# A change to a kernel

A Trainium2 kernel in raw Bass. Each change is traced through the code before it is run; then its result is given, and at the end why.

## The inputs

From the reference program:

~~~python
D_MODEL = 1024
BATCH = 1
SEQ = 512
DEPTH = 2
DEC_BATCH = 8
DEC_SEQ = 16
PAST_LEN = 512
CHUNK = 64
N_EVEN = (DEPTH + 1) // 2
N_ODD = DEPTH // 2
HEAD_DIM = 64
MIX_WIDTH = D_MODEL
FOX_WIDTH = MIX_WIDTH // 2
FOX_HEADS = FOX_WIDTH // HEAD_DIM
RW_WIDTH = MIX_WIDTH - FOX_WIDTH
RW_HEADS = RW_WIDTH // HEAD_DIM
W_LORA = 64
A_LORA = 64
G_LORA = 128
FOX_COLS = 3 * FOX_WIDTH + FOX_HEADS
RW_OFF_W = 3 * RW_WIDTH
RW_OFF_A = RW_OFF_W + W_LORA
RW_OFF_G = RW_OFF_A + A_LORA
RW_COLS = RW_OFF_G + G_LORA
EVEN_IN = FOX_COLS + RW_COLS
Q_BLOCK = 128
GM_CHUNK = 128
GM_GROUPS = 8
GM_WIDTH = D_MODEL
GM_GDIM = GM_WIDTH // GM_GROUPS
D_FF = 2816
FFN_RES_SCALE = 0.5
RMS_EPS = 1e-6
LN_EPS = 1e-5
GN_EPS = 64e-5
kernel_name = 'fox_rwkv7_gmlp_streaming_step'
~~~

The reference program's inputs, by name, type and shape:

~~~text
x_prompt: float32 [1, 512, 1024]
x_sample: float32 [8, 16, 1024]
cache_fox_k: float32 [1, 8, 512, 8, 64]
cache_fox_v: float32 [1, 8, 512, 8, 64]
cache_fox_logf: float32 [1, 8, 512, 8]
state_rwkv: float32 [1, 8, 8, 64, 64]
state_rwkv_shift: float32 [1, 8, 1, 1792]
norm_g: float32 [2, 6, 1024]
ffn_w_in: float32 [2, 2, 1024, 5632]
ffn_w_out: float32 [2, 2, 2816, 1024]
even_w_in: float32 [1, 1024, 3336]
fox_bf: float32 [1, 8]
rw_mu: float32 [1, 1792]
rw_w0: float32 [1, 512]
rw_w2: float32 [1, 64, 512]
rw_a0: float32 [1, 512]
rw_a2: float32 [1, 64, 512]
rw_g2: float32 [1, 128, 512]
rw_kk: float32 [1, 512]
rw_ka: float32 [1, 512]
rw_rk: float32 [1, 8, 64]
rw_ln_g: float32 [1, 512]
rw_ln_b: float32 [1, 512]
even_w_out: float32 [1, 1024, 1024]
gm_w_in: float32 [1, 1024, 2048]
gm_ln_g: float32 [1, 1024]
gm_ln_b: float32 [1, 1024]
gm_w_s: float32 [1, 8, 128, 128]
gm_b_s: float32 [1, 8, 128]
gm_w_out: float32 [1, 1024, 1024]
~~~

## The kernel

This version passes the check below. Parts that the changes do not touch are left out, as marked.

~~~python
import math
from contextlib import ExitStack
import concourse.bass as bass
from concourse import mybir
F32 = mybir.dt.float32
F32R = mybir.dt.float32r
ALU = mybir.AluOpType
ACT = mybir.ActivationFunctionType
AX = mybir.AxisListType.X
P = 128
D = 1024
KD = D // P
SEQ = 512
NSEQ, NEW = 8, 16
TT = SEQ // P + NSEQ * NEW // P
TOK = TT * P
# ... lines 17 to 21 left out
FOXH, HEAD = 8, 64
FOXW = FOXH * HEAD
# ... lines 24 to 29 left out
TURN_BANKS = (6, 0, 6, 4, 6)
TURN_AT = ((0, 7), (1, 5))
RING = TAIL = 7
# ... lines 33 to 40 stand in the diff
        out[name] = slice(at, at + n)
        at += n
    return out, at
ATT_AT, ATT_N = columns(ATT)
# ... lines 45 to 92 left out
def before(stage, what):
    total = 0
    for name, counts in STAGES.items():
        if name == stage:
            return total
        total += counts[what]
    raise KeyError(stage)
def build(nc, io):
    ctx = ExitStack()
    with ctx:
        def sb(name, shape, dt=F32):
            return ctx.enter_context(nc.sbuf_tensor(name, shape, dt))
        def sem(name):
            return ctx.enter_context(nc.semaphore(name))
# ... lines 107 to 116 left out
        norm_buf = sb("norm_buf", [P, 4 * D])
        g_post, g_pre = norm_buf[:, 0:D], norm_buf[:, D:2 * D]
        squares = [norm_buf[:, 2 * D:3 * D], norm_buf[:, 3 * D:4 * D]]
        xn_buf = sb("xn_buf", [P, 2 * D])
        xn = [xn_buf[:, 0:D], xn_buf[:, D:2 * D]]
        stat = sb("stat", [P, 8, TT])
        ident = sb("ident", [P, P])
# ... lines 124 to 134 left out
        with ExitStack() as even:
# ... lines 136 to 139 left out
            logf = eb("logf", [P, TT, FOXH])
            with ExitStack() as fox:
                def fb(name, shape, dt=F32):
                    return fox.enter_context(nc.sbuf_tensor(name, shape, dt))
                qk = fb("qk", [P, 8, TOK])
                vtok = fb("vtok", [P, TT, FOXW])
                att_const = fb("att_const", [P, ATT_N])
                rmax, nmax = fb("rmax", [P, 8]), fb("nmax", [P, 8])
                esum, rsum = fb("esum", [P, 8]), fb("rsum", [P, 8])
                f_raw = fb("f_raw", [P, KD, FOXH])
                f_hi = fb("f_hi", [P, KD, FOXH], F32R)
                f_lo = fb("f_lo", [P, KD, FOXH], F32R)
# ... lines 152 to 161 stand in the diff
                rw_const = wb("rw_const", [P, RWC_N])
                par = wb("par", [P, 34])
                shift = wb("shift", [P, NSEQ * 14])
# ... lines 165 to 175 left out
        with ExitStack() as odd:
            def ob(name, shape):
                return odd.enter_context(nc.sbuf_tensor(name, shape, F32))
            u_cols = ob("u_cols", [P, KD, TOK])
            ws, ws_t = ob("ws", [P, KD, P]), ob("ws_t", [P, KD, P])
            ws_new, ws_new_t = ob("ws_new", [P, KD, P]), ob("ws_new_t", [P, KD, P])
            ln_g, ln_b = ob("ln_g", [P, D]), ob("ln_b", [P, D])
# ... lines 183 to 193 stand in the diff
        c_rows = norm_buf[:, :].rearrange("p (h c) -> p h c", c=SEQ)
# ... lines 195 to 206 stand in the diff
        def level_mask(lv):
            return rwc["levels"][:, (lv - 1) * P:lv * P]
        par_rows, shift_rows = rows_raw[0:34, 0:P], rows_raw[0:NSEQ * 14, P:2 * P]
        t0, t1, t2, t3, t4, t5, t6, t7, t8, t9 = (yflat[:, 512 * i:512 * i + 512] for i in range(10))
        gram = yflat[:, 0:4096].rearrange("p (h c) -> p h c", h=8)
        t_inv = yflat[:, 4096:5120]
# ... lines 213 to 224 left out
        ps = ctx.enter_context(nc.psum_tensor("ps", [P, 8, 512], F32))
        s_x = [sem(f"x{t}_loaded") for t in range(TT)]
# ... lines 227 to 231 left out
        s_pair_read = [sem("gate_read"), sem("up_read")]
# ... lines 233 to 247 left out
        s_xnew = sem("x_updated")
# ... lines 249 to 251 left out
        s_alo = sem("act_lo_written")
        s_store, s_rsp = sem("y_stored"), sem("prompt_state_stored")
# ... lines 254 to 260 stand in the diff
            "scores", "scores_with_bias", "exponentials", "row_sum_inverse", "sum_diagonals"))
        s_pt, s_pta, s_ptd, s_o, s_oh, s_ol = (sem(n) for n in (
            "prob_turned", "prob_t_by_act", "prob_t_by_dve", "fox_out", "fox_hi", "fox_lo"))
        s_rwc, s_par, s_st = sem("rw_loaded"), sem("rw_parameters"), sem("states_loaded")
        s_rwd, s_rwa, s_rwe, s_rwp = (sem(f"rw_{n}_steps") for n in ("dve", "act", "pe", "pool"))
        s_gm, s_ws0, s_wt, s_wt_read = (sem(n) for n in (
            "spatial_loaded", "ws_new_cleared", "spatial_turned", "spatial_read"))
# ... lines 268 to 283 stand in the diff
        def halves(buf, k):
            if isinstance(k, int):
                return buf[:, k, :].rearrange("p (a b) -> p a b", a=2)
            return buf[:, bass.ds(k, 1), :].rearrange("p o (a b) -> p (o a) b", a=2)
# ... lines 288 to 291 left out
        def sp_row(sp, i, base, half_base, src):
            sp.wait_ge(s_row_lo, base + i + 1)
            sp.dma_start(row_raw[i % 2][:, :], src).then_inc(s_row_raw[i % 2], 16)
        def act_split_pair(act, c, n):
            act.wait_ge(s_pair_raw[c], (n + 1) * 16)
            act.wait_ge(s_pair_mm[c], n + 1)
            act.activation(pair_hi[c][:, :, :], pair_raw[c][:, :, :], ACT.Copy).then_inc(s_pair_hi[c], 1)
# ... lines 299 to 304 left out
        def act_split_row(act, i, base, half_base):
            n = ring(base)
            act.wait_ge(s_row_raw[i % 2], (half_base + i // 2 + 1) * 16)
            if base + i >= n:
                act.wait_ge(s_row_mm, base + max(0, i - n + 1))
            act.activation(row_hi[i % n][:, :], row_raw[i % 2][:, :], ACT.Copy).then_inc(s_row_hi, 1)
        def dve_split_row(dve, i, base):
            n = ring(base)
            dve.wait_ge(s_row_hi, base + i + 1)
            dve.tensor_tensor(row_lo[i % n][:, :], row_raw[i % 2][:, :], row_hi[i % n][:, :].bitcast(F32),
                              ALU.subtract).then_inc(s_row_lo, 1)
        def pe_pair(pe, n):
            for c in range(2):
                pe.wait_ge(s_pair_lo[c], n + 2)
                pe.wait_ge(s_pair_read[c], n + 1)
# ... lines 320 to 327 left out
        def pe_first_pair(pe, n, m=None):
            for c in range(2):
                pe.wait_ge(s_pair_lo[c], n + 2)
                pe.wait_ge(s_pair_read[c], n + 1)
# ... lines 332 to 348 left out
        def pe_rows(pe, kt, groups, base, group_base, left_hi, left_lo, left_ready, m=None):
            def products(g, k, t):
                i, bank = g * kt + k, (ODD_BANKS if g % 2 else EVEN_BANKS)[t]
                n = ring(base)
                for w, a in ((row_hi, left_hi), (row_hi, left_lo), (row_lo, left_hi)):
                    mm = pe.matmul(ps[:, bank, :], a[:, k, t * P:(t + 1) * P], w[i % n][:, :],
                                   start=(k == 0 and w is row_hi and a is left_hi),
                                   stop=(k == kt - 1 and w is row_lo))
                if t == TT - 1:
                    mm.then_inc(s_row_mm, 1)
                elif k == kt - 1:
                    mm.then_inc(s_out, 1)
            for g in range(groups):
                by_row = kt - TAIL if m is not None and g == groups - 1 else kt
                for k in range(by_row):
                    pe.wait_ge(s_row_lo, base + g * kt + k + 3)
# ... lines 365 to 372 left out
                if by_row < kt:
                    for t in range(TT):
                        for k in range(by_row, kt):
                            if t == 0:
                                pe.wait_ge(s_row_lo, base + g * kt + k + 3)
# ... lines 378 to 382 left out
        def wait_output(eng, g, t, kt, base, group_base):
            if t < TT - 1:
                eng.wait_ge(s_out, (group_base + g) * (TT - 1) + t + 1)
            else:
                eng.wait_ge(s_row_mm, base + (g + 1) * kt)
        def splits_and_outputs(kt, groups, split, evict, last=True):
# ... lines 389 to 509 left out
        def act_root_ahead(act, m, s):
# ... lines 511 to 520 left out
            act.activation(stat[:, 4, s:s + 1], stat[:, 3, s:s + 1], ACT.Sqrt, bias=eps[:, 0:1],
                           scale=1 / D).then_inc(s_rt[1], 1)
# ... lines 523 to 537 left out
        def act_norm(act, m, scale, groups):
            first = 10 * (m - 1)
            for s in range(TT):
# ... lines 541 to 549 left out
                act.activation(stat[:, 1, s:s + 1], stat[:, 6, s:s + 1], ACT.Sqrt, bias=stat[:, 7, s:s + 1],
                               scale=1 / D / scale ** 2).then_inc(s_rt[0], 1)
# ... lines 552 to 640 left out
        NQ, NQK, NRW = 2, 4, 7
# ... lines 642 to 679 left out
        def act_even_in(act):
# ... lines 681 to 701 left out
            act.activation(f_tmp[:, :, :], logf[:, :, :], ACT.Abs).then_inc(s_fa, 1)
            act.wait_ge(s_fa, 1)
            act.activation(f_tmp[:, :, :], f_tmp[:, :, :], ACT.Exp, scale=-1.0).then_inc(s_fa, 1)
            act.wait_ge(s_fa, 2)
            act.activation(f_tmp[:, :, :], f_tmp[:, :, :], ACT.Ln, bias=1.0).then_inc(s_fa, 1)
        def dve_even_in(dve):
# ... lines 708 to 712 left out
            def tile(n, dst, last, scale=None):
# ... lines 714 to 716 left out
                if scale is None:
                    dve.tensor_copy(dst, wide(2)).then_inc(s_pair_read[1], 1)
                else:
                    dve.tensor_scalar(dst, wide(2), scale, None, ALU.mult).then_inc(s_pair_read[1], 1)
# ... lines 721 to 732 left out
            dve.tensor_copy(f_rows.rearrange("p (a b) -> p a b", a=2), ps[0:FOXH, 6:8, 0:HALF]).then_inc(s_f_read, 1)
# ... lines 734 to 739 left out
            for t in range(TT):
                wait_output(dve, 0, t, KD, r0, g0)
                dve.tensor_copy(vtok[:, t, :], ps[:, EVEN_BANKS[t], :]).then_inc(s_evict, 1)
            dve.wait_ge(s_fa, 3)
            dve.wait_ge(s_z, 1)
            dve.scalar_tensor_tensor(out=logf[:, :, :], in0=logf[:, :, :], scalar=0.0, in1=f_tmp[:, :, :],
                                     op0=ALU.min, op1=ALU.subtract).then_inc(s_logf, 1)
# ... lines 747 to 760 left out
        def dve_even_outputs(dve):
            dve.wait_ge(s_pair_read[0], before("even_in", 0) + NQK + NRW + 1)
            dve.wait_ge(s_pair_read[1], before("even_in", 0) + NQK + NRW + 1)
            dve.tensor_copy(last_cols[:, :, 0:1], rw[:, :, SEQ:SEQ + 1]).then_inc(s_last, 1)
# ... lines 765 to 774 left out
        def sp_even_outputs(sp):
            sp.wait_ge(s_evict, (before("even_in", 2) + 1) * TT + 1)
# ... lines 777 to 784 left out
            sp.wait_ge(s_logf, 1)
            store(sp, io["fl_p"][0, 0].rearrange("(t p) h -> p t h", p=P), logf[:, 0:4, :])
            store(sp, io["fl_s"][0].rearrange("s t h -> (s t) h"), logf[:, 4, :])
        def pe_prompt_c(pe):
            pe.wait_ge(s_att_const, 16)
            pe.wait_ge(s_logf, 1)
            pe.wait_ge(s_kt_read, TT + 2)
            for t in range(4):
                mm = pe.matmul(ps[0:FOXH, 1, t * P:SEQ], logf[:, t, :], tri_ones[:, 0:SEQ - t * P],
                               start=(t == 0), stop=(t == 3))
# ... lines 795 to 801 stand in the diff
        def pe_prompt_rows(pe):
# ... lines 803 to 809 stand in the diff
                act.activation(c_rows[:, h, :], ps[:, h, :], ACT.Copy).then_inc(s_cra, 1)
        PSTEPS = 16
# ... lines 812 to 814 left out
        def act_prompt(act):
            def exponentials(n):
                p, qt, kl, b = pstep(n)
                for h in range(2):
# ... lines 819 to 821 left out
                    act.activation(prob[n % 2][h][:, 0:kl], prob[n % 2][h][:, 0:kl], ACT.Exp,
                                   bias=nmax[:, b + h:b + h + 1], scale=-1.0,
                                   accum_out=esum[:, b + h:b + h + 1]).then_inc(s_ex, 1)
            exponentials(0)
            for n in range(PSTEPS + 1):
# ... lines 827 to 833 left out
                if n < PSTEPS:
# ... lines 835 to 838 left out
                    act.activation(prob_t[0][:, 0:kl], ps[:, 4, 0:kl], ACT.Copy).then_inc(s_pta, 1)
        def dve_prompt(dve):
            def biased(n):
                p, qt, kl, b = pstep(n)
                for h in range(2):
# ... lines 844 to 846 left out
                    dve.tensor_tensor_reduce(out=prob[n % 2][h][:, 0:kl], in0=ps[:, b + h, 0:kl],
                                             in1=c_rows[:, 2 * p + h, 0:kl], scale=1.0, scalar=3e38,
                                             op0=ALU.add, op1=ALU.min,
                                             accum_out=nmax[:, b + h:b + h + 1]).then_inc(s_bs, 1)
            def diagonals(n):
                b = pstep(n)[3]
                dve.wait_ge(s_ex, 2 * n + 2)
                dve.reciprocal(rsum[:, b:b + 2], esum[:, b:b + 2]).then_inc(s_rs, 1)
# ... lines 855 to 863 left out
            for n in range(PSTEPS + 1):
                if n + 1 < PSTEPS:
                    biased(n + 1)
                if n >= 1:
# ... lines 868 to 870 left out
                    dve.tensor_tensor(act_lo[:, p, cols], ps[:, 6 + (n - 1) % 2, 0:P],
                                      act_hi[:, p, cols].bitcast(F32), ALU.subtract).then_inc(s_ol, 1)
# ... lines 873 to 880 left out
        def pe_prompt(pe):
            def scores(n):
                p, qt, kl, b = pstep(n)
                if n >= 2:
                    pe.wait_ge(s_bs, 2 * n - 2)
                for h in range(2):
                    rows = slice(64 * h, 64 * h + 64)
                    pe.matmul(ps[:, b + h, 0:kl], qk[rows, p, qt * P:(qt + 1) * P], qk[rows, 4 + p, 0:kl],
                              start=True, stop=False)
                for h in range(2):
                    pe.matmul(ps[:, b + h, qt * P:kl], ident[:, :], causal, start=False, stop=True)\
                      .then_inc(s_sc, 1)
            def turn(n):
                p, qt, kl, b = pstep(n)
                pe.wait_ge(s_dg, n + 1)
                for h in range(2):
                    if n:
                        pe.wait_ge(s_ptd if h else s_pta, n)
                    for k in range(qt + 1):
                        mm = pe.matmul(ps[:, 4 + h, k * P:(k + 1) * P], prob[n % 2][h][:, k * P:(k + 1) * P],
                                       sum_diag[n % 2][:, h, :], start=True, stop=True)
                    mm.then_inc(s_pt, 1)
            def outputs(n):
                p, qt, kl, b = pstep(n)
                pe.wait_ge(s_pta, n + 1)
                pe.wait_ge(s_ptd, n + 1)
                if n >= 2:
                    pe.wait_ge(s_ol, n - 1)
                for k in range(qt + 1):
                    for h in range(2):
                        mm = pe.matmul(ps[64 * h:64 * h + 64, 6 + n % 2, 0:P],
                                       vtok[:, k, p * P + 64 * h:p * P + 64 * h + 64],
                                       prob_t[h][:, k * P:(k + 1) * P], start=(k == 0), stop=(k == qt))
                mm.then_inc(s_o, 1)
            pe.wait_ge(s_cra, FOXH // 2)
            pe.wait_ge(s_crd, FOXH // 2)
            scores(0)
            for n in range(PSTEPS + 1):
                if n + 1 < PSTEPS:
                    scores(n + 1)
                if n >= 1:
# ... lines 922 to 1098 stand in the diff
            return v.rearrange("p (k o) -> p k o", o=1).broadcast_to([P, n, c])
        def same(v, n):
            return v.rearrange("p (o c) -> p o c", o=1).broadcast_to([P, n, v.shape[-1]])
# ... lines 1102 to 1114 left out
        def stepper(eng, signal, steps, kind):
            names = steps["streams" if kind == "streams" else "prompt"]
            at = [0]
            def to(place):
                if kind == "ahead" and place > at[0]:
                    eng.wait_ge(signal, at[0] + 1)
                    eng.sem_inc(signal, place - at[0])
                    at[0] = place
            def step(ins, name):
                assert names[at[0]] == name, (names[at[0]], name)
                ins.then_inc(signal, 1)
                at[0] += 1
            return step, lambda name: to(names.index(name)), lambda: to(len(names))
# ... lines 1128 to 1133 stand in the diff
                src = io[name][0]
                if name == "rw_rk":
                    src = src.rearrange("h d -> (h d)")
# ... lines 1137 to 1156 left out
            for h in range(2):
                store(sp, io["rs_s"][0].rearrange("s (p h) v k -> h v (s p) k", h=2)[h],
# ... lines 1159 to 1165 stand in the diff
            act.wait_ge(s_par, 1)
            act.activation(par[:, :], ps[:, 0, 0:34], ACT.Copy)
            act.activation(shift[:, :], ps[:, 0, 128:240], ACT.Copy).then_inc(s_par, 1)
# ... lines 1169 to 1220 left out
        def dve_decay_ahead(dve, N, step, streams):
            D, A, E, L = N
# ... lines 1223 to 1305 left out
        def dve_rwkv_tile(dve, tile, streams, to_streams):
            D, A, E, L = tile_counts(tile, streams)
# ... lines 1308 to 1334 left out
            last = levels(streams)[-1]
# ... lines 1336 to 1343 left out
            if streams:
                for h in range(2):
                    rows = slice(64 * h, 64 * h + 64)
# ... lines 1347 to 1382 left out
            if streams:
                for h in range(8):
                    rows = slice(64 * (h % 2), 64 * (h % 2) + 64)
# ... lines 1386 to 1393 left out
        def act_rwkv_tile(act, tile, streams, to_streams):
            D, A, E, L = tile_counts(tile, streams)
# ... lines 1396 to 1422 left out
            else:
                for c in range(2):
                    act.wait_ge(s_rwe, E(f"r{c}"))
                    rows = slice(64 * c, P)
                    step(act.activation(r1[rows, :], ps[rows, 0, :], ACT.Copy), f"r{c}")
                    act.wait_ge(s_rwe, E(f"u{c}"))
                    rows = slice(64 * c, 64 * c + 64)
# ... lines 1430 to 1433 left out
                for h in range(2):
                    rows = slice(64 * h, 64 * h + 64)
# ... lines 1436 to 1459 left out
        def pool_rwkv_tile(pool, tile, streams, to_streams):
            D, A, E, L = tile_counts(tile, streams)
# ... lines 1462 to 1477 left out
        def pe_rwkv_tile(pe, tile, streams, to_streams):
            D, A, E, L = tile_counts(tile, streams)
# ... lines 1480 to 1495 left out
            for h in range(8):
                rows = slice(64 * (h % 2), 64 * (h % 2) + 64)
# ... lines 1498 to 1512 left out
            last = levels(streams)[-1]
# ... lines 1514 to 1582 left out
            else:
                for c in range(2):
# ... lines 1585 to 1601 left out
                    rows = slice(64 * c, 64 * c + 64)
# ... lines 1603 to 1637 left out
        def sp_mixer_out(sp, stage, w, load_next, first=0, last=OUT_N * KD):
# ... lines 1639 to 1717 left out
        def act_gmlp(act):
# ... lines 1719 to 1748 left out
            for t in range(TT):
                act.wait_ge(s_gated, t + 1)
                act.activation(act_hi[:, :, t * P:(t + 1) * P], gated[t % 2], ACT.Copy).then_inc(s_ghi, 1)
# ... lines 1752 to 1805 left out
        def _(sp):
# ... lines 1807 to 1833 left out
            for t in range(TT):
                sp.wait_ge(s_xnew, 5 * (NORMS - 1) + t + 1)
# ... lines 1836 to 1841 left out
        def _(pool):
            pool.memset(ident[:, :], 0.0).then_inc(s_const, 1)
# ... lines 1844 to 1847 left out
            pool.memset(eps[:, 1:2], 0.0).then_inc(s_const, 1)
            pool.wait_ge(s_const, 3)
# ... lines 1850 to 1862 stand in the diff
            for m in (2, 3, 4):
                pool_norm(pool, m)
            pool.wait_ge(s_xnew, 5 * 4)
            pool.memset(ws_new[:, :, :], 0.0).then_inc(s_ws0, 1)
            pool_norm(pool, 5)
            pool_norm(pool, 6)
        @block.scalar
# ... lines 1870 to 1877 stand in the diff
            act_even_in(act)
            act_prompt_rows(act)
# ... lines 1880 to 1897 left out
        def _(dve):
            dve.sem_inc(s_rwd, 1)
            dve.sem_inc(s_pair_lo[0], 1)
            dve.sem_inc(s_pair_lo[1], 1)
            dve.sem_inc(s_pair_read[1], 1)
# ... lines 1903 to 1910 stand in the diff
            dve_even_outputs(dve)
            dve_prompt_c(dve)
# ... lines 1913 to 1924 left out
        @block.tensor
        def _(pe):
# ... lines 1927 to 1934 stand in the diff
            pe_ffn(pe, 0, 0, 1)
            pe_even_in(pe)
# ... lines 1937 to 1954 left out
OUTS = {"y_prompt": (1, SEQ, D), "y_sample": (NSEQ, NEW, D), "fk_p": (1, 1, SEQ, FOXH, HEAD),
# ... lines 1956 to 1958 left out
        "gv_s": (1, NSEQ, NEW, D)}
def att_constants():
    import numpy as np
    s, t = np.arange(P)[:, None], np.arange(P)[None, :]
    c = np.zeros((P, ATT_N), np.float32)
# ... lines 1964 to 1973 stand in the diff
    s, t = np.arange(P)[:, None], np.arange(P)[None, :]
    c = np.zeros((P, RWC_N), np.float32)
    for name, chunk in (("tril_p", 64), ("tril_s", NEW)):
        block = s // chunk == t // chunk
        c[:, RWC_AT[name]] = np.concatenate([block & (s < t), block & (s <= t)], 1)
# ... lines 1979 to 1998 left out
    arrays, io = {}, {}
    for name, a in given.items():
        arrays[f"in_{name}_dram"] = a
        io[name] = nc.dram_tensor(f"in_{name}_dram", a.shape, _mybir.dt.from_np(a.dtype), kind="ExternalInput").ap()
    for i, (name, shape) in enumerate(OUTS.items()):
        io[name] = nc.dram_tensor(f"out_{i}_dram", shape, _mybir.dt.float32, kind="ExternalOutput").ap()
# ... lines 2005 to 2007 left out
~~~

## The check

Each version is built for the chip and then run in the instruction-level simulator with its race detector on. The run must end, and the outputs must be finite and agree with the reference within bounds. A version can fail by a data race, a semaphore race, a deadlock, NaN or inf, wrong values, a read of memory that it has not written, or a refusal by the build. The simulator fills memory that was never written with NaN and refuses most reads of bytes that still belong to an earlier tile.

## Change 1, to the kernel above

~~~diff
--- before.py
+++ after.py
@@ -33,8 +33,7 @@
 FFN = (FF_CHUNKS * FF_K, FF_CHUNKS * OUT_N * FF_K, FF_CHUNKS * OUT_N)
 STAGES = {"ffn0": FFN, "even_in": (11, KD, 1), "even_out": (0, OUT_N * KD, OUT_N), "ffn1": FFN, "ffn2": FFN,
           "gm_in": (KD // 2, OUT_N * KD, OUT_N), "gm_out": (0, OUT_N * KD, OUT_N), "ffn3": FFN, "end": (0, 0, 0)}
-ATT = {"tri_ones": 512, "tri_streams": P, "causal": P, "sel8": FOXH, "minus_ones": P,
-       "minus_heads": P}
+ATT = {"tri_ones": 512, "tri_streams": P, "causal": P}
 def columns(table):
     at, out = 0, {}
     for name, n in table.items():
@@ -152,10 +151,13 @@
                 f_tmp = fb("f_tmp", [P, TT, FOXH])
                 bf_all = fb("bf_all", [P, FOXH])
                 pair_cols = fb("pair_cols", [P, 8, P])
-                qk_new = head_rows = pair_cols
-                f_cache = [fb(f"f_cache{i}", [P, 4, FOXH]) for i in range(2)]
-                q_rows = fb("q_rows", [P, 656])
-                c8 = fb("c8", [FOXH, SEQ])
+                head_rows = pair_cols
+                q_blocks = pair_cols[:, :, :].rearrange("p b (k c) -> p b k c", k=4)
+                logf_all = fb("logf_all", [P, NSEQ * FOXH])
+                f_all = fb("f_all", [P, 4, NSEQ * FOXH])
+                sel_all = fb("sel_all", [NSEQ * FOXH, NSEQ, P])
+                c8_buf = fb("c8", [P, SEQ])
+                c8, k_new = c8_buf[0:FOXH, :], c8_buf[:, :].rearrange("p (k c) -> p k c", k=4)
             with ExitStack() as wkv:
                 def wb(name, shape, dt=F32):
                     return wkv.enter_context(nc.sbuf_tensor(name, shape, dt))
@@ -183,11 +185,9 @@
             bs, bs_new = ob("bs", [1, KD, P]), ob("bs_new", [1, KD, P])
             ln_stat = ob("ln_stat", [P, 6, TT])
         gated = [xn[i].rearrange("p (g t) -> p g t", t=P) for i in range(2)]
-        f_rows = q_rows[0:FOXH, 0:TOK]
+        f_rows = xn_buf[0:FOXH, 0:TOK]
         att = {n: att_const[:, ATT_AT[n]] for n in ATT}
-        tri_ones, tri_streams, causal, sel8 = (att[n] for n in ("tri_ones", "tri_streams", "causal", "sel8"))
-        sel8 = sel8[0:FOXH]
-        minus_ones, minus_heads = att["minus_ones"], att["minus_heads"][0:FOXH]
+        tri_ones, tri_streams, causal = (att[n] for n in ("tri_ones", "tri_streams", "causal"))
         yflat = y[:, :, :].rearrange("p t d -> p (t d)")
         ktok = yflat[:, 0:TT * FOXW].rearrange("p (t c) -> p t c", c=FOXW)
         last_rows = yflat[0:9, 2560:2560 + 14 * P]
@@ -195,12 +195,12 @@
         prob = [[xn_buf[:, 1024 * i + 512 * h:1024 * i + 512 * h + 512] for h in range(2)] for i in range(2)]
         prob_t = [pair_raw[h][:, 0:4, :].rearrange("p k c -> p (k c)") for h in range(2)]
         sum_diag = [pair_raw[0][:, 4 + 2 * i:6 + 2 * i, :] for i in range(2)]
-        v_cache = [yflat[:, 2048 * i:2048 * i + 2048].rearrange("p (a c) -> p a c", c=FOXW) for i in range(2)]
-        k_cache = [norm_buf[:, 2048 * i:2048 * i + 2048].rearrange("p (a c) -> p a c", c=FOXW) for i in range(2)]
         new_mask = yflat[:, 4096:5120].rearrange("p (b c) -> p b c", c=P)
+        k_cache, v_cache = ([buf[:, 2048 * i:2048 * i + 2048].rearrange("p (a c) -> p a c", c=FOXW)
+                             for buf in (yflat, norm_buf)] for i in range(2))
         kt_cache = [pair_raw[i][:, :, :].rearrange("p (a k) c -> p a (k c)", a=2) for i in range(2)]
         prob2, prob_t2 = xn_buf[:, 0:TOK], xn_buf[:, TOK:2 * TOK]
-        c_stream = xn_buf[0:FOXH, 2 * TOK:3 * TOK]
+        c_all, out2 = xn_buf[0:NSEQ * FOXH, 2 * TOK:3 * TOK], xn_buf[:, 3 * TOK:3 * TOK + P]
         rwc = {n: rw_const[:, RWC_AT[n]] for n in RWC}
         tril_p, tril_s, two_heads, reset_p, reset_s, stream_rows = (rwc[n] for n in (
             "tril_p", "tril_s", "two_heads", "reset_p", "reset_s", "stream_rows"))
@@ -254,7 +254,7 @@
         s_f_raw, s_f_hi, s_f_split, s_f_mm = (sem(n) for n in ("f_raw_loaded", "f_hi_written", "f_split", "f_products"))
         s_att_const, s_z, s_fa, s_logf = (sem(n) for n in ("att_const_loaded", "f_logits", "f_functions", "logf_done"))
         s_rw0, s_last, s_kt, s_kt_read = (sem(n) for n in ("rw_zeroed", "last_cols_copied", "k_turned", "k_read"))
-        s_c, s_c8, s_qrow0 = sem("c_summed"), sem("c8_copied"), sem("q_rows_cleared")
+        s_c, s_c8 = sem("c_summed"), sem("c8_copied")
         s_hr0, s_hr = sem("head_rows_cleared"), sem("head_rows_set")
         s_cr, s_cra, s_crd = sem("c_rows"), sem("c_rows_by_act"), sem("c_rows_by_dve")
         s_sc, s_bs, s_ex, s_rs, s_dg = (sem(n) for n in (
@@ -268,16 +268,16 @@
         s_mean, s_vsq, s_vroot, s_vinv, s_vgain, s_v, s_new_v = (sem(n) for n in (
             "v_mean", "v_squares", "v_root", "v_inverse", "v_times_gain", "v_normalised", "new_v_stored"))
         s_spatial, s_gated, s_ghi, s_glo = (sem(n) for n in ("spatial_products", "gated", "gated_hi", "gated_lo"))
-        s_qkn, s_f_read = sem("qk_new_copied"), sem("f_rows_copied")
+        s_f_read, s_fall, s_call, s_callr = (sem(n) for n in (
+            "f_rows_copied", "f_all_loaded", "c_all_summed", "c_all_read"))
+        s_sel0, s_sel, s_qb0, s_qkn = (sem(n) for n in ("sel_all_cleared", "sel_all_set", "q_blocks_cleared", "qk_new_set"))
         s_kc = [sem(f"k_cache{i}_loaded") for i in range(2)]
         s_vc = [sem(f"v_cache{i}_loaded") for i in range(2)]
-        s_fc = [sem(f"f_cache{i}_loaded") for i in range(2)]
-        s_mx2, s_rs2 = sem("row_max2"), sem("row_sum_inverse2")
-        s_tk, s_c2, s_kta, s_ktd, s_cs, s_q2 = (sem(n) for n in (
-            "cache_turned", "c2_summed", "kt01_read", "kt23_read", "c2_read", "q_rows_set"))
-        s_sc2, s_nm2, s_ex2, s_pm2, s_pt2, s_ptr2, s_o2, s_oh2, s_ol2 = (sem(n + "2") for n in (
-            "scores", "minus_max", "exponentials", "probabilities", "prob_turned", "prob_t_read", "fox_out", "fox_hi",
-            "fox_lo"))
+        s_tk, s_kta, s_ktd = (sem(n) for n in ("cache_turned", "kt01_read", "kt23_read"))
+        s_sc2, s_mn2, s_ex2, s_rs2, s_pt2, s_ptr2 = (sem(n + "2") for n in (
+            "scores", "minimum", "exponentials", "row_sum_inverse", "prob_turned", "prob_t_read"))
+        s_o2, s_on2, s_ot2, s_oh2, s_ol2 = (sem(n + "2") for n in (
+            "products", "products_scaled", "products_turned", "fox_hi", "fox_lo"))
         block = ctx.enter_context(nc.Block())
         def wide(b):
             return ps[:, b:b + 2, 0:HALF]
@@ -795,7 +795,7 @@
             mm.then_inc(s_c, 1)
         def dve_prompt_c(dve):
             dve.wait_ge(s_c, 1)
-            dve.tensor_copy(c8[:, :], ps[0:FOXH, 1, :]).then_inc(s_c8, 1)
+            dve.tensor_copy(c8, ps[0:FOXH, 1, :]).then_inc(s_c8, 1)
             for h in range(1, FOXH, 2):
                 dve.wait_ge(s_cr, h + 1)
                 dve.tensor_copy(c_rows[:, h, :], ps[:, h, :]).then_inc(s_crd, 1)
@@ -803,7 +803,7 @@
             pe.wait_ge(s_hr, 1)
             pe.wait_ge(s_c8, 1)
             for h in range(FOXH):
-                pe.matmul(ps[:, h, :], head_rows[0:FOXH, h, :], c8[:, :], start=True, stop=True).then_inc(s_cr, 1)
+                pe.matmul(ps[:, h, :], head_rows[0:FOXH, h, :], c8, start=True, stop=True).then_inc(s_cr, 1)
         def act_prompt_rows(act):
             for h in range(0, FOXH, 2):
                 act.wait_ge(s_cr, h + 1)
@@ -922,177 +922,211 @@
                     outputs(n - 1)
                 if n < PSTEPS:
                     turn(n)
-        def after(n, lag=0):
-            return n + (3 - lag)
         flat = ps[:, :, :].rearrange("p b c -> p (b c)")
         def sp_streams(sp):
+            for b in range(NSEQ):
+                sp.dma_start(f_all[:, :, FOXH * b:FOXH * b + FOXH],
+                             io["cache_fox_logf"][0, b].rearrange("(t p) h -> p t h", p=P)).then_inc(s_fall, 16)
             sp.wait_ge(s_store, sum(stores))
-            sp.wait_ge(s_ol, PSTEPS)
             sp.dma_start(new_mask, io["new_mask"].rearrange("p (b c) -> p b c", c=P)).then_inc(s_att_const, 16)
-            with sp.Fori(0, NSEQ // 2) as i:
-                for slot in range(2):
-                    b = 2 * i + slot
-                    one = lambda a: a[0, bass.ds(b, 1)]
-                    sp.wait_ge(s_tk, after(b, 2))
-                    sp.dma_start(k_cache[slot][:, :, :],
-                                 one(io["cache_fox_k"]).rearrange("o (t p) h d -> p (o t) (h d)", p=P))\
-                      .then_inc(s_kc[slot], 16)
-                    sp.wait_ge(s_c2, after(b, 2))
-                    sp.dma_start(f_cache[slot][:, :, :],
-                                 one(io["cache_fox_logf"]).rearrange("o (t p) h -> p (o t) h", p=P))\
-                      .then_inc(s_fc[slot], 16)
-                    sp.wait_ge(s_o2, after(b, 2))
-                    sp.dma_start(v_cache[slot][:, :, :],
-                                 one(io["cache_fox_v"]).rearrange("o (t p) h d -> p (o t) (h d)", p=P))\
-                      .then_inc(s_vc[slot], 16)
+            for b in range(NSEQ):
+                slot = b % 2
+                if b == 1:
+                    sp.wait_ge(s_ol, PSTEPS)
+                if b >= 2:
+                    sp.wait_ge(s_tk, 2 * (b - 1))
+                sp.dma_start(k_cache[slot], io["cache_fox_k"][0, b].rearrange("(t p) h d -> p t (h d)", p=P))\
+                  .then_inc(s_kc[slot], 16)
+                if b >= 2:
+                    sp.wait_ge(s_o2, b - 1)
+                sp.dma_start(v_cache[slot], io["cache_fox_v"][0, b].rearrange("(t p) h d -> p t (h d)", p=P))\
+                  .then_inc(s_vc[slot], 16)
         def pe_streams(pe):
-            def keys(i, slot):
-                b = 2 * i + slot
-                pe.wait_ge(s_kc[slot], 16 * i + 16)
-                pe.wait_ge(s_kta, after(b, 1))
-                pe.wait_ge(s_ktd, after(b, 1))
-                for p in (1, 2, 3, 0):
-                    if p == 0:
-                        pe.wait_ge(s_ol2, after(b, 2))
+            def keys(b):
+                pe.wait_ge(s_kc[b % 2], 16 * (b // 2 + 1))
+                if b:
+                    pe.wait_ge(s_kta, b)
+                    pe.wait_ge(s_ktd, b)
+                for p in range(4):
+                    if p == 2 and b >= 2:
+                        turn_out(b - 2)
+                    if p == 3 and b >= 2:
+                        pe.wait_ge(s_on2, b - 1)
                     for k in range(4):
-                        mm = pe.transpose(ps[:, p, k * P:(k + 1) * P], k_cache[slot][:, k, p * P:(p + 1) * P],
+                        mm = pe.transpose(ps[:, p, k * P:(k + 1) * P], k_cache[b % 2][:, k, p * P:(p + 1) * P],
                                           ident[:, :])
-                mm.then_inc(s_tk, 1)
-                pe.wait_ge(s_fc[slot], 16 * i + 16)
-                pe.wait_ge(s_ptr2, after(b, 2))
+                    if p % 2:
+                        mm.then_inc(s_tk, 1)
+            def forgets():
+                pe.wait_ge(s_fall, 16 * NSEQ)
+                rows = slice(0, NSEQ * FOXH)
                 for k in range(4):
-                    pe.matmul(ps[0:FOXH, 6, k * P:SEQ], f_cache[slot][:, k, :], tri_ones[:, 0:SEQ - k * P],
+                    pe.matmul(ps[rows, 6, k * P:SEQ], f_all[:, k, :], tri_ones[:, 0:SEQ - k * P],
                               start=(k == 0), stop=(k == 3))
                 for k in range(4):
-                    pe.matmul(ps[0:FOXH, 7, 0:P], f_cache[slot][:, k, :], tri_ones[:, P:2 * P],
-                              start=(k == 0), stop=False)
-                pe.matmul(ps[0:FOXH, 7, 0:P], logf[:, 4, :], tri_streams, start=False, stop=True)\
-                  .then_inc(s_c2, 1)
+                    pe.matmul(ps[rows, 7, 0:P], f_all[:, k, :], tri_ones[:, P:2 * P], start=(k == 0), stop=False)
+                pe.matmul(ps[rows, 7, 0:P], logf_all[:, :], tri_streams, start=False, stop=True)\
+                  .then_inc(s_call, 1)
             def scores(b):
-                pe.wait_ge(s_kta, after(b))
-                pe.wait_ge(s_ktd, after(b))
-                pe.wait_ge(s_q2, after(b))
-                pe.wait_ge(s_ex2, after(b, 1))
+                pe.wait_ge(s_kta, b + 1)
+                pe.wait_ge(s_ktd, b + 1)
                 for p in range(4):
-                    pe.matmul(ps[:, 4, :], q_rows[:, p * P:(p + 1) * P], kt_cache[p // 2][:, p % 2, :], start=(p == 0), stop=False)
-                pe.matmul(ps[:, 4, :], minus_heads, c_stream[0:FOXH, 0:SEQ], start=False, stop=True)
+                    pe.matmul(ps[32 * p:32 * p + 32, 4, :], q_blocks[:, b, p, :], kt_cache[p // 2][:, p % 2, :],
+                              start=True, stop=False, skip_group_check=True)
                 for p in range(4):
-                    pe.matmul(ps[:, 5, 0:P], q_rows[:, p * P:(p + 1) * P], qk_new[:, 4 + p, :],
-                              start=(p == 0), stop=False)
-                pe.matmul(ps[:, 5, 0:P], minus_heads, c_stream[0:FOXH, SEQ:TOK], start=False, stop=False)
-                pe.matmul(ps[:, 5, 0:P], ident[:, :], new_mask[:, bass.ds(b, 1), :].rearrange("p o c -> p (o c)"),
-                          start=False, stop=True).then_inc(s_sc2, 1)
-            def turn(b, last=False):
-                pe.wait_ge(s_pm2, after(b))
-                pe.wait_ge(s_cs, after(b, 0 if last else -1))
+                    pe.matmul(ps[32 * p:32 * p + 32, 5, 0:P], q_blocks[:, b, p, :], k_new[:, p, :],
+                              start=True, stop=False, skip_group_check=True)
+                pe.matmul(ps[:, 4, :], sel_all[:, b, :], c_all[:, 0:SEQ], start=False, stop=True, skip_group_check=True)
+                pe.matmul(ps[:, 5, 0:P], sel_all[:, b, :], c_all[:, SEQ:TOK], start=False, stop=False,
+                          skip_group_check=True)
+                pe.matmul(ps[:, 5, 0:P], ident[:, :], new_mask[:, b, :], start=False, stop=True,
+                          skip_group_check=True).then_inc(s_sc2, 1)
+            def turn(b):
+                pe.wait_ge(s_ex2, b + 1)
+                if b:
+                    pe.wait_ge(s_ptr2, b)
+                if b >= 2:
+                    pe.wait_ge(s_ol2, b - 1)
                 for k in range(5):
                     mm = pe.transpose(flat[:, 6 * 512 + k * P:6 * 512 + (k + 1) * P], prob2[:, k * P:(k + 1) * P],
                                       ident[:, :])
                 mm.then_inc(s_pt2, 1)
-            def products(i, slot):
-                b = 2 * i + slot
-                pe.wait_ge(s_ptr2, after(b))
-                pe.wait_ge(s_vc[slot], 16 * i + 16)
-                pe.wait_ge(s_ol2, after(b, 1))
-                for p in range(4):
-                    for k in range(5):
-                        v = v_cache[slot][:, k, p * P:(p + 1) * P] if k < 4 else vtok[:, 4, p * P:(p + 1) * P]
-                        mm = pe.matmul(ps[:, 0, p * 32:p * 32 + 32], v, prob_t2[:, k * P + p * 32:k * P + p * 32 + 32],
-                                       start=(k == 0), stop=(k == 4))
+            def products(b):
+                pe.wait_ge(s_ptr2, b + 1)
+                pe.wait_ge(s_vc[b % 2], 16 * (b // 2 + 1))
+                for k in range(5):
+                    for p in range(4):
+                        v = v_cache[b % 2][:, k, p * P:(p + 1) * P] if k < 4 else vtok[:, 4, p * P:(p + 1) * P]
+                        mm = pe.matmul(ps[32 * p:32 * p + 32, 3, 0:P], prob_t2[:, k * P + p * 32:k * P + p * 32 + 32],
+                                       v, start=(k == 0), stop=(k == 4), skip_group_check=True)
                 mm.then_inc(s_o2, 1)
+            def turn_out(b):
+                pe.wait_ge(s_on2, b + 1)
+                pe.transpose(ps[:, 7, P:2 * P], out2, ident[:, :]).then_inc(s_ot2, 1)
             pe.wait_ge(s_ol, PSTEPS)
             pe.wait_ge(s_att_const, 32)
-            keys(0, 0)
+            pe.wait_ge(s_sel, 1)
+            pe.wait_ge(s_qkn, 1)
+            keys(0)
+            forgets()
+            pe.wait_ge(s_callr, 1)
             scores(0)
-            def step(i, slot):
-                keys(i + slot, 1 - slot)
-                turn(2 * i + slot)
-                scores(2 * i + slot + 1)
-                products(i, slot)
-            with pe.Fori(0, NSEQ // 2 - 1) as i:
-                step(i, 0)
-                step(i, 1)
-            step(NSEQ // 2 - 1, 0)
-            turn(NSEQ - 1, True)
-            products(NSEQ // 2 - 1, 1)
+            for b in range(NSEQ):
+                if b + 1 < NSEQ:
+                    keys(b + 1)
+                else:
+                    turn_out(b - 1)
+                turn(b)
+                if b + 1 < NSEQ:
+                    scores(b + 1)
+                products(b)
+            turn_out(NSEQ - 1)
         def diagonal(buf, h, b):
-            return buf[64 * h:64 * h + 64, 0:4, bass.ds(SEQ + NEW * b, NEW)]
+            return buf[64 * h:64 * h + 64, 0:4, SEQ + NEW * b:SEQ + NEW * b + NEW]
         def products(h):
-            return ps[64 * h:64 * h + 64, 0, 0:P].rearrange("p (a c) -> p a c", c=32)[:, :, NEW * h:NEW * h + NEW]
+            return ps[64 * h:64 * h + 64, 7, P:2 * P].rearrange("p (a c) -> p a c", c=32)[:, :, NEW * h:NEW * h + NEW]
         def act_streams(act):
             def keys(b):
-                act.wait_ge(s_sc2, after(b, 1))
-                act.wait_ge(s_tk, after(b))
+                act.wait_ge(s_tk, 2 * b + 1)
+                if b:
+                    act.wait_ge(s_sc2, b)
                 act.activation(kt_cache[0], ps[:, 0:2, :], ACT.Copy).then_inc(s_kta, 1)
-                act.wait_ge(s_c2, after(b))
-                act.activation(c_stream[0:FOXH, :], flat[0:FOXH, 6 * 512:6 * 512 + TOK], ACT.Copy).then_inc(s_cs, 1)
-                for h in range(2):
-                    rows = slice(64 * h, 64 * h + 64)
-                    ins = act.activation(
-                        q_rows[rows, NEW * h:NEW * h + 640].rearrange("p (a c) -> p a c", c=160)[:, :, 0:NEW],
-                        qk_new[rows, 0:4, bass.ds(NEW * b, NEW)], ACT.Copy, scale=-1.0)
-                ins.then_inc(s_q2, 1)
             def soft(b):
-                act.wait_ge(s_nm2, after(b))
-                act.wait_ge(s_pt2, after(b, 1))
-                act.activation(prob2[:, :], flat[:, 4 * 512:4 * 512 + TOK], ACT.Exp, bias=nmax[:, 0:1],
+                act.wait_ge(s_mn2, b + 1)
+                if b:
+                    act.wait_ge(s_pt2, b)
+                act.activation(prob2[:, :], flat[:, 4 * 512:4 * 512 + TOK], ACT.Exp, bias=nmax[:, 0:1], scale=-1.0,
                                accum_out=esum[:, 0:1]).then_inc(s_ex2, 1)
             def turned(b):
-                act.wait_ge(s_pt2, after(b))
-                act.wait_ge(s_o2, after(b, 1))
+                act.wait_ge(s_pt2, b + 1)
+                if b:
+                    act.wait_ge(s_o2, b)
                 act.activation(prob_t2[:, :], flat[:, 6 * 512:6 * 512 + TOK], ACT.Copy).then_inc(s_ptr2, 1)
             def outputs(b):
-                act.wait_ge(s_o2, after(b))
+                act.wait_ge(s_ot2, b + 1)
                 act.activation(diagonal(act_hi, 0, b), products(0), ACT.Copy)
                 act.activation(diagonal(act_hi, 1, b), products(1), ACT.Copy).then_inc(s_oh2, 1)
-            act.wait_ge(s_qrow0, 1)
-            act.wait_ge(s_ol, PSTEPS)
-            act.activation(qk_new[:, :, :], qk[:, :, SEQ:TOK], ACT.Copy).then_inc(s_qkn, 1)
-            act.wait_ge(s_qkn, 1)
             keys(0)
+            act.wait_ge(s_call, 1)
+            act.activation(c_all, flat[0:NSEQ * FOXH, 6 * 512:6 * 512 + TOK], ACT.Copy).then_inc(s_callr, 1)
             soft(0)
-            with act.Fori(0, NSEQ - 1) as b:
-                keys(b + 1)
+            for b in range(NSEQ):
+                if b:
+                    outputs(b - 1)
+                if b + 1 < NSEQ:
+                    keys(b + 1)
                 turned(b)
-                soft(b + 1)
-                outputs(b)
-            turned(NSEQ - 1)
+                if b + 1 < NSEQ:
+                    soft(b + 1)
             outputs(NSEQ - 1)
         def dve_streams(dve):
             def keys(b):
-                dve.wait_ge(s_sc2, after(b, 1))
-                dve.wait_ge(s_tk, after(b))
+                dve.wait_ge(s_tk, 2 * b + 2)
+                if b:
+                    dve.wait_ge(s_sc2, b)
                 dve.tensor_copy(kt_cache[1], ps[:, 2:4, :]).then_inc(s_ktd, 1)
             def soft(b):
-                dve.wait_ge(s_sc2, after(b))
-                dve.tensor_reduce(rmax[:, 0:1], flat[:, 4 * 512:4 * 512 + TOK], AX, ALU.max).then_inc(s_mx2, 1)
-                dve.wait_ge(s_mx2, b + 1)
-                dve.tensor_scalar(nmax[:, 0:1], rmax[:, 0:1], -1.0, None, ALU.mult).then_inc(s_nm2, 1)
+                dve.wait_ge(s_sc2, b + 1)
+                if b:
+                    dve.wait_ge(s_ex2, b)
+                dve.tensor_reduce(nmax[:, 0:1], flat[:, 4 * 512:4 * 512 + TOK], AX, ALU.min).then_inc(s_mn2, 1)
+            def scaled(b):
+                dve.wait_ge(s_rs2, b + 1)
+                dve.wait_ge(s_o2, b + 1)
+                if b:
+                    dve.wait_ge(s_ot2, b)
+                dve.tensor_scalar(out2, ps[:, 3, 0:P], rsum[:, 0:1], None, ALU.mult).then_inc(s_on2, 1)
             def total(b):
-                dve.wait_ge(s_ex2, after(b))
-                dve.wait_ge(s_pm2, after(b, 1))
+                dve.wait_ge(s_ex2, b + 1)
+                if b:
+                    dve.wait_ge(s_on2, b)
                 dve.reciprocal(rsum[:, 0:1], esum[:, 0:1]).then_inc(s_rs2, 1)
             def outputs(b):
-                dve.wait_ge(s_oh2, after(b))
+                dve.wait_ge(s_oh2, b + 1)
                 for h in range(2):
                     ins = dve.tensor_tensor(diagonal(act_lo, h, b), products(h), diagonal(act_hi, h, b).bitcast(F32),
                                             ALU.subtract)
                 ins.then_inc(s_ol2, 1)
-            dve.memset(q_rows[:, :], 0.0).then_inc(s_qrow0, 1)
             keys(0)
             soft(0)
             total(0)
-            with dve.Fori(0, NSEQ - 1) as b:
-                keys(b + 1)
-                soft(b + 1)
-                total(b + 1)
-                outputs(b)
+            for b in range(NSEQ):
+                if b:
+                    outputs(b - 1)
+                if b + 1 < NSEQ:
+                    keys(b + 1)
+                    soft(b + 1)
+                scaled(b)
+                if b + 1 < NSEQ:
+                    total(b + 1)
             outputs(NSEQ - 1)
+        def pool_fox_setup(pool):
+            pool.wait_ge(s_xnew, 5)
+            pool.memset(head_rows[0:FOXH, :, :], 0.0).then_inc(s_hr0, 1)
+            pool.memset(sel_all[:, :, :], 0.0).then_inc(s_sel0, 1)
+            pool.wait_ge(s_hr0, 1)
+            pool.affine_select(out=head_rows[0:FOXH, :, :], in_=head_rows[0:FOXH, :, :], compare_op=ALU.not_equal,
+                               fill=1.0, base=0, pattern=[[-1, FOXH], [0, P]], channel_multiplier=1).then_inc(s_hr, 1)
+            pool.wait_ge(s_sel0, 1)
+            sel = sel_all[:, :, :].rearrange("p b (h q) -> p b h q", q=NEW)
+            pool.affine_select(out=sel, in_=sel, compare_op=ALU.not_equal, fill=1.0, base=0,
+                               pattern=[[-FOXH, NSEQ], [-1, FOXH], [0, NEW]], channel_multiplier=1).then_inc(s_sel, 1)
         def pool_streams(pool):
-            with pool.Fori(0, NSEQ) as b:
-                pool.wait_ge(s_rs2, b + 1)
-                pool.tensor_tensor(prob2[:, :], prob2[:, :], rsum[:, 0:1].broadcast_to([P, TOK]), ALU.mult)\
-                    .then_inc(s_pm2, 1)
+            for c in range(2):
+                pool.wait_ge(s_pair_read[c], before("even_in", 0) + NQK + NRW + 1)
+            pool.wait_ge(s_cr, FOXH)
+            pool.memset(q_blocks, 0.0).then_inc(s_qb0, 1)
+            pool.wait_ge(s_qb0, 1)
+            for h in range(2):
+                rows = slice(64 * h, 64 * h + 64)
+                for p in range(4):
+                    pool.tensor_copy(q_blocks[rows, :, p, NEW * h:NEW * h + NEW],
+                                     qk[rows, p, SEQ:TOK].rearrange("p (b q) -> p b q", q=NEW)).then_inc(s_qb0, 1)
+            pool.wait_ge(s_qb0, 9)
+            pool.wait_ge(s_logf, 1)
+            pool.tensor_copy(logf_all[:, :].rearrange("p (b h) -> p b h", b=NSEQ),
+                             logf[:, 4:5, :].broadcast_to([P, NSEQ, FOXH]))
+            pool.tensor_copy(k_new, qk[:, 4:8, SEQ:TOK]).then_inc(s_qkn, 1)
         F4 = lambda a: a.rearrange("p (k c) -> p k c", k=4)
         H8 = lambda a: a.rearrange("p (h c) -> p h c", h=8)
         def stretch(v, n, c):
@@ -1128,6 +1162,7 @@
         DECAY = 0.5 * math.exp(-0.5)
         def sp_rwkv(sp):
             sp.wait_ge(s_qkn, 1)
+            sp.wait_ge(s_ol, PSTEPS)
             sp.dma_start(rw_const[:, :], io["rw_const"]).then_inc(s_rwc, 16)
             sp.dma_start(par_rows[0:14, :], io["rw_mu"][0].rearrange("(i c) -> i c", c=P)).then_inc(s_rwc, 16)
             for n, name in enumerate(("rw_kk", "rw_ka", "rw_rk", "rw_ln_g", "rw_ln_b")):
@@ -1159,7 +1194,7 @@
                       state_raw[64 * h:64 * h + 64, :, 64 * h:64 * h + 64])
         def pe_rwkv_setup(pe):
             pe.wait_ge(s_rwc, 16 * 13)
-            pe.wait_ge(s_ol2, NSEQ + 2)
+            pe.wait_ge(s_ol2, NSEQ)
             pe.transpose(ps[:, 0, 0:34], par_rows[0:34, :], ident[0:34, 0:34])
             pe.transpose(ps[:, 0, 128:240], shift_rows[:, :], ident[0:112, 0:112]).then_inc(s_par, 1)
         def act_rwkv_setup(act):
@@ -1850,13 +1885,8 @@
             pool.affine_select(out=ident[:, :], in_=ident[:, :], compare_op=ALU.not_equal, fill=1.0,
                                base=0, pattern=[[-1, P]], channel_multiplier=1).then_inc(s_const, 1)
             pool.sem_inc(s_rwp, 1)
-            pool.sem_inc(s_pm2, 2)
             pool_norm(pool, 1)
-            pool.wait_ge(s_xnew, 5)
-            pool.memset(head_rows[0:FOXH, :, :], 0.0).then_inc(s_hr0, 1)
-            pool.wait_ge(s_hr0, 1)
-            pool.affine_select(out=head_rows[0:FOXH, :, :], in_=head_rows[0:FOXH, :, :], compare_op=ALU.not_equal,
-                               fill=1.0, base=0, pattern=[[-1, FOXH], [0, P]], channel_multiplier=1).then_inc(s_hr, 1)
+            pool_fox_setup(pool)
             pool_streams(pool)
             pool_rwkv_first(pool)
             rwkv(pool, pool_rwkv_tile)
@@ -1870,8 +1900,6 @@
         def _(act):
             act.sem_inc(s_pair_read[0], 1)
             act.sem_inc(s_rwa, 1)
-            for s in (s_kta, s_cs, s_q2, s_ex2, s_ptr2, s_oh2):
-                act.sem_inc(s, 2)
             act_first_norm(act)
             act_ffn(act, 0, 1)
             act_norm(act, 1, 0.5, 4)
@@ -1903,8 +1931,6 @@
             dve.sem_inc(s_hid_lo, 1)
             dve.sem_inc(s_row_lo, 2)
             dve.sem_inc(s_evict, 1)
-            for s in (s_ktd, s_nm2, s_ol2):
-                dve.sem_inc(s, 2)
             dve_first_norm(dve)
             dve_norm(dve, 1, 0.5, dve_ffn(dve, 0))
             dve_even_in(dve)
@@ -1927,8 +1953,6 @@
             pe.sem_inc(s_rwe, 1)
             pe.sem_inc(s_pair_mm[0], 1)
             pe.sem_inc(s_pair_mm[1], 1)
-            for s in (s_tk, s_c2, s_sc2, s_pt2, s_o2):
-                pe.sem_inc(s, 2)
             pe.wait_ge(s_const, 4)
             for t in range(3):
                 pe_turn(pe, 0, t)
@@ -1964,10 +1988,7 @@
     c[:, ATT_AT["tri_ones"]] = np.concatenate([s <= t, np.ones((P, 512 - P), bool)], 1)
     c[:, ATT_AT["tri_streams"]] = (s // NEW == t // NEW) & (s <= t)
     c[:, ATT_AT["causal"]] = np.where(t <= s, 0, 1e30)
-    c[0:FOXH, ATT_AT["sel8"]] = np.eye(FOXH)
-    c[:, ATT_AT["minus_ones"]] = -1
-    c[0:FOXH, ATT_AT["minus_heads"]] = np.where(np.arange(FOXH)[:, None] == t // NEW, -1, 0)
-    new = [np.where((t // NEW == b) & (t % NEW <= s % NEW), 0, -1e30) for b in range(NSEQ)]
+    new = [np.where((t // NEW == b) & (t % NEW <= s % NEW), 0, 1e30) for b in range(NSEQ)]
     return c, np.concatenate(new, 1).astype(np.float32)
 def rw_constants():
     import numpy as np
~~~

### Trace

1. The hunks in order.
- `ATT` and `att_constants`: three constants go; `new_mask` fills +1e30.
- fox scope: `q_blocks` is a view of `pair_cols`; new `logf_all`, `f_all`, `sel_all`; `c8` and `k_new` share `c8_buf`.
- `f_rows` moves to `xn_buf[0:8, 0:640]`.
- The caches are repacked into `yflat` and `norm_buf`; `c_all` and `out2` sit in `xn_buf`.
- Semaphores are renamed and their pre-increments removed.
- The four `*_streams` functions are unrolled and use banks 0 to 7.
- `pool_fox_setup` and a new `pool_streams`.
- `sp_rwkv` gains `s_ol`; `pe_rwkv_setup` waits for `s_ol2` at 8.

2. Cache layout. The outer loop is over i and the inner over buf. So `k_cache` = [yflat 0:2048, norm_buf 0:2048] and `v_cache` = [yflat 2048:4096, norm_buf 2048:4096].
- Slot 0 is `yflat`, covered by `s_store`.
- Slot 1 overlays `c_rows` and is loaded after `if b == 1: sp.wait_ge(s_ol, PSTEPS)`.
- Reloads wait for `s_tk` at 2(b-1): b=2 gives 2 (keys(0) done), b=7 gives 12 (keys(5) done). `s_o2` at b-1 is products(b-2).
- The reuse is closed by those waits.

3. New DMAs moved above `s_ol`. Eight `f_all` loads are issued with no wait in this function, and `new_mask` loses its `s_ol` wait.
- `f_all` is fox-scoped, and its bytes may alias other scopes' buffers. The waits that precede `sp_streams` are left out.
- `s_fall` is waited only at the full 128.
- `s_att_const`: `pe_prompt_c` waits at 16. Can the second increment meet that wait? The stores include `logf`, behind `s_logf`, but no printed line puts the `new_mask` DMA after that PE wait. Before the change `s_ol` did so. The position of the first load and the waits around it are left out, so this stays open as a possible semaphore race.

4. `xn_buf` columns. `prob2` is 0:640, `prob_t2` 640:1280, `c_all` 1280:1920 and `out2` 1920:2048, so they are disjoint and fit.
- `c_all` is written after `s_call`, which follows PE's `s_ol` wait, so the prompt `prob` is finished.
- `f_rows` now overlays `xn[0]`. It is written after the f products, and its later readers are left out.

5. Banks 0 to 3 across trips.
- `s_tk` rises twice per keys: ACT waits 2b+1 for banks 0 and 1, DVE waits 2b+2 for banks 2 and 3.
- keys(b) waits `s_kta` and `s_ktd` at b.
- Bank 3 also holds products(b-2), read by scaled(b-2); `p == 3` waits `s_on2` at b-1.
- products(b) overwrites the keys(b+1) turn in bank 3. scores(b+1) comes earlier on PE and waited `s_ktd` at b+2.
- Last trip: products(7) follows turn_out(6), which waits `s_on2` at 7.
- No bank is shared unordered here.

6. Banks 4 and 5.
- The old `s_ex2` wait in scores is gone. turn(b) precedes scores(b+1) and waits `s_ex2` at b+1, and the Exp itself waited `s_mn2`, so both readers are done.
- The four `start=True` matmuls write partitions 0, 32, 64 and 96. The Trainium skill, PSUM — Partial Sum Buffer, states that the written bits are cleared per bank and quadrant, and that column tiles may share a bank. The full-width `sel_all` matmul therefore accumulates.

7. Banks 6 and 7. turn(b) fills bank 6 and bank 7 columns 0:128; turn_out writes bank 7 columns 128:256. Does turn_out meet a reader of the same bank?
- turn_out(b-2) inside keys(b) waits `s_on2` at b-1. That follows `s_o2` at b-1, which follows `s_ptr2` at b-1, so turned(b-2) has finished.
- It overwrites what outputs(b-3) read; turn(b-1-… ) is the wrong guard to name. The PE order is keys(b-1), turn(b-2), scores(b-1), products(b-2), keys(b). turn(b-2) waits `s_ol2` at b-3, which covers outputs(b-4) only.
- outputs(b-3) on DVE precedes scaled(b-2) in the queue, and `s_on2` follows scaled. This is a cross-engine write after read that rests on the DVE's FIFO queue and on the later instruction's completion increment.
- turn(b-1) then waits `s_ol2` at b-2, which is again outputs(b-3).

8. Step 7's last line needs recounting. turn(n) waits `s_ol2` at n-1, which means n-1 completions: outputs(0) to outputs(n-2).
- So turn(b-2) covers outputs(b-4), and turn(b-1) covers outputs(b-3).
- Real numbers: PE trip b=1 runs keys(2), containing turn_out(0), then turn(1). turn(1) waits `s_ex2` at 2 and `s_ptr2` at 1, and `if b >= 2` skips `s_ol2`.
- On ACT, trip 0 ends with soft(1), and trip 1 begins with outputs(0), which waits `s_ot2` at 1 and reads bank 7 columns 128:256.
- turn(1) writes bank 7 columns 0:128 in its fifth transpose, on all partitions. Nothing orders it against outputs(0) on ACT or DVE.
- Middle trip: turn(4) waits `s_ol2` at 3 (outputs(2)), while turn_out(3) sits in keys(5) just before it and outputs(3) is free to run.

9. Checking which turn_out sits in keys(2). The line is `if p == 2 and b >= 2: turn_out(b - 2)`, so keys(2) holds turn_out(0), and keys(2) is called in trip b=1 before turn(1).
- DVE's scaled(0) follows keys(1) and soft(1), and waits for products(0), so there is no cycle.
- The count in step 8 stands: for turn(n), the concurrent reader is outputs(n-1), whereas the wait covers outputs(n-2).
- A second pair follows. On ACT, turned(n) comes after outputs(n-1), but DVE's outputs(n-1) starts on `s_oh2` and reads bank 7. turned(n) reads banks 6 and 7 after waiting only `s_pt2` and `s_o2`.
- The same skill page states that two engines on one bank and quadrant collide, at disjoint columns too, and reads against reads as well. The bytes differ, so this is a bank conflict.

10. Small buffers.
- `nmax`: soft waits `s_ex2` at b.
- `rsum`: `s_on2` at b, then `s_rs2`.
- `esum`: the Exp of b+1 waits `s_mn2` at b+2, from DVE soft(b+1). That comes after total(b) in the queue, with no wait on `s_rs2` until scaled(b). The order rests on the FIFO queue and on the later instruction's completion increment, `s_mn2`.
- `out2`: `s_ot2` at b.

11. Pool.
- The `q_blocks` memset and `k_new` follow `s_cr` at 8, so `head_rows` and `c8` have been read.
- `logf_all` carries no increment; `s_qkn` sits on the next copy, and each core handles its own partitions of both copies in order.
- `sel_all` selects partition 8b+h.
- The signs agree with min and `scale=-1.0`, as in the prompt path, which uses `qk` unnegated.
- Space grows by about 5 KiB in `sel_all` and `f_all`; the total cannot be formed.

12. Weighing.
- No deadlock or wrong value was found.
- The `s_att_const` question depends on lines that are left out.
- The printed lines leave turn(n) unordered against outputs(n-1) in bank 7, first at n=1, and that holds on every trip.
- The bytes are disjoint, so a byte-only detector could let it through. The forecast is a PSUM bank conflict reported as a data race.

Verdict before the run: it fails with a data race (chance of passing: 30 in 100).

### Result

The version failed with a data race.

~~~text
PsumBankConflict: PSUM bank conflict (core 0): Activation READ(ps) and the earlier PE WRITE(ps) both use PSUM bank 7, partitions 0-31, and nothing orders them: the earlier instruction is PE instruction #4461 and engine Activation is only synchronized with PE instructions through #4448.
Prior Instruction I-8205 :  PE Matmult out=[dt.float32@ps_set+3584:[[4096, 128], [1, 128]]] in=[dt.float32@ident_set:[[128, 128], [1, 128]], dt.float32@xn_buf_set+512:[[2048, 128], [1, 128]]] start_tensor_calc=True stop_tensor_calc=True is_transpose=True tile_size=(128, 128) tile_position=(0, 0)  update:S[prob_turned2]++1
Current Instruction I-1831 : ACT Activation wait:S[products_turned2]>=1 out=[dt.float32r@act_hi_set+512:[[5120, 64], [640, 4], [1, 16]]] in=[dt.float32@ps_set+3712:[[4096, 64], [32, 4], [1, 16]], 0, 1, 0] func=ActivationFunctionType.Copy 
~~~

## Trying a fix

Step 8 found it: the PE write at `ps` offset 3584 is the fifth transpose of `turn(1)`, and the Activation read at 3712 is `outputs(0)`. `turn(b)` must wait for `s_ol2` at `b` from `b` equal to 1, covering both engines' bank 7 reads.

~~~diff
--- before.py
+++ after.py
@@ -986,6 +986,5 @@
                 if b:
                     pe.wait_ge(s_ptr2, b)
-                if b >= 2:
-                    pe.wait_ge(s_ol2, b - 1)
+                    pe.wait_ge(s_ol2, b)
                 for k in range(5):
                     mm = pe.transpose(flat[:, 6 * 512 + k * P:6 * 512 + (k + 1) * P], prob2[:, k * P:(k + 1) * P],
~~~

`turn_out(b - 1)` precedes `turn(b)` on PE, and `outputs(b - 1)` needs only that and earlier work, so the new wait cannot close a cycle. It also orders DVE's `outputs(b - 1)` before ACT's `turned(b)`, and `outputs(6)` before `turn_out(7)`. No space changes. The main risk is a hidden fault at the hand-over to the left-out rwkv code, since Pool no longer follows `s_rs2` through the streams. Chance of passing: 77 in 100.

The patched version passed the check.

The passing run confirms the cure: with `s_ol2` awaited at b, both engines' bank 7 reads end before `turn(b)` writes; the patched version was not run on a chip. The wait gives up the overlap of `turn(b)` with `outputs(b - 1)` and that of `turned(b)` with DVE's `outputs(b - 1)`, and all banks stay as the change placed them. The forecast's hand-over risk was a guess at left-out lines, and the checker raised nothing there.

## Why change 1 failed

The Trainium skill, PSUM — Partial Sum Buffer, states the rule that decides the case: two engines must not access one bank and quadrant at once, even at disjoint columns. That page says such an overlap on a chip raises a collision error and mostly returns wrong data to the reader; a chip was not run.

Before the change, the streams' outputs were formed and read in bank 0, so no `outputs` read could meet a turn in banks 6 and 7.

The trace in hindsight. The forecast was right. Step 8 decided it.

Step 7 holds: turn(n) waits for `s_ol2` at n-1, so turn(b-2) covers the outputs up to b-4, and turn(b-1), which follows keys(b) on PE, covers those up to b-3. Step 8 is false only in saying that step 7's last line needs recounting; its recount gives the same figures.

Step 11's "about 5 KiB" is 4096 + 1024 bytes, plus 256 for `logf_all`. That is what `sel_all` and `f_all` add; it does not count what the change removes: `q_rows` (2624 bytes), two `f_cache` buffers (256) and 264 columns of `att_const` (1056), so the printed lines grow by 1440 bytes per partition.

Step 9's second pair, turned(n) against DVE's outputs(n-1), closes in the patched version, since `s_pt2` now follows `s_ol2`.

Step 3's questions rested on left-out lines, as did step 4's later readers of `f_rows`; the patched version keeps those lines and the checker raised nothing. Step 12's doubt about a byte-only detector is settled: it checks banks.

To carry over. When a change packs two results into different columns of one PSUM bank, list every engine that touches the bank on each trip. Recount whether each access is ordered against the other engines' latest accesses to the same bank and quadrant, reads against reads too, including trips where an `if b >= 2` guard skips the wait.
